# A change to a kernel

A Trainium2 kernel in Tile. Each change is traced through the code before it is run; then its result is given, and at the end why.

## The inputs

From the reference program:

~~~python
D_MODEL = 1024
BATCH = 1
SEQ = 512
DEPTH = 1
SB_HEADS = 8
SB_HEAD_DIM = 64
SB_WIDTH = SB_HEADS * SB_HEAD_DIM
SB_BLOCK = 128
GLA_HEADS = 4
GLA_DK = 64
GLA_DV = 128
GLA_KW = GLA_HEADS * GLA_DK
GLA_VW = GLA_HEADS * GLA_DV
GLA_RANK = 16
GLA_TAU = 16.0
GLA_CHUNK = 64
D_FF = 2816
CONV_WIDTH = 3
EPS = 1e-6
IN_SIZES = (SB_WIDTH, SB_WIDTH, SB_WIDTH,
            GLA_KW, GLA_KW, GLA_VW, GLA_VW,
            GLA_RANK,
            D_MODEL, D_MODEL)
IN_TOTAL = sum(IN_SIZES)
DEPTH_2 = 2
GRID_W = 64
POOL_WINDOWS = (2, 4, 8, 16)
N_POOL_GROUPS = 4
POOL_GROUP_DIM = D_MODEL // 8
POOL_DIM = N_POOL_GROUPS * POOL_GROUP_DIM
ATT_HEADS = 8
ATT_KV_HEADS = 2
ATT_HEAD_DIM = D_MODEL // 16
ATT_Q_DIM = ATT_HEADS * ATT_HEAD_DIM
ATT_KV_DIM = ATT_KV_HEADS * ATT_HEAD_DIM
Q_BLOCK = 128
ROPE_THETA = 10000.0
EVEN_IN_DIM = POOL_DIM + ATT_Q_DIM + 2 * ATT_KV_DIM
EVEN_MIX_DIM = POOL_DIM + ATT_Q_DIM
MLSTM_HEADS = 8
MLSTM_QK_DIM = D_MODEL // 16
N_GATES = 4 * MLSTM_HEADS
def setup_inputs(seed=0):
    out = dict(first_inputs(seed))
    for name, value in second_inputs(seed + 1).items():
        if name != "x":
            out[name + "_2"] = value
    return out
def setup_inputs(seed=0):
    import zlib
    import numpy as np
    out = dict(_drawn_inputs(seed))
    spreads = {}
    factors = {'norm_mix_g': 2.862,
     'b_gate': 8.0,
     'b_alpha': 3.321,
     'gla_norm_g': 7.572,
     'norm_ffn_g': 3.556,
     'conv_b': 8.0,
     'ev_b_pool_2': 5.955,
     'ev_q_gain_2': 8.0,
     'ev_k_gain_2': 8.0,
     'od_conv_b_2': 24.249}
    for name, (base, spread) in spreads.items():
        noise = np.random.default_rng([zlib.crc32(name.encode()), seed]).standard_normal(out[name].shape)
        drawn = base * np.exp(spread * noise) if base else spread * noise
        out[name] = __import__('jax').numpy.asarray(drawn.astype(out[name].dtype))
    for name, factor in factors.items():
        out[name] = (out[name] * factor).astype(out[name].dtype)
    return out
~~~

## The kernel

This version passes the check below. Parts that the changes do not touch are left out, as marked.

~~~python
from contextlib import ExitStack
import numpy as np
import concourse.bass as bass
import concourse.tile as tile
from concourse import mybir
from concourse._compat import with_exitstack
F32 = mybir.dt.float32
F32R = mybir.dt.float32r
U32 = mybir.dt.uint32
AF = mybir.ActivationFunctionType
ALU = mybir.AluOpType
AX = mybir.AxisListType
P = 128
D = 1024
T = 512
KC = D // P
TB = T // P
FF = 2816
NF = FF // P
EPS = 1e-6
# ... lines 21 to 26 stand in the diff
def _k_major(units, key, src, layer, cols, kc=KC):
    for k in range(0, kc, 2):
        units.append(((key, k // 2), src, layer, [(kk * P, cols) for kk in (k, k + 1)]))
def _columns(units, key, src, layer, cols, kc=KC):
    units.append((key, src, layer, [(k * P, cols) for k in range(kc)]))
def _ffn_units(units, name, a, g, o):
    for half, (i0, i1) in enumerate(HALVES):
        for i in range(i0, i1):
            if half == 0 and i < 2:
                if i == 0:
                    for k in range(0, KC, 2):
# ... lines 38 to 42 left out
                        units.append(((name, "first", k // 2), None, None, bl))
                continue
# ... lines 45 to 51 stand in the diff
    u = []
# ... lines 53 to 63 stand in the diff
    for n in range(KC):
        for j in range(2):
# ... lines 66 to 80 left out
    for n in range(KC):
        c = _r(n * P, n * P + P)
        bl = [(k * P, c) for k in range(4)]
        for g in range(4):
            bl.append((np.concatenate([512 + 64 * h + _r(0, 64) for h in (g, 4 + g)]), c))
# ... lines 86 to 92 stand in the diff
    _k_major(u, ("ov", 1), "od_w_in_2", 0, _r(1536, 2048))
    for p in range(4):
# ... lines 95 to 102 left out
PLAN = plan()
def _blocks(unit):
    key, src, layer, bl = unit
    for b in bl:
        yield b if len(b) == 4 else (b[0], b[1], src, layer)
WIDTHS = [sum(len(b[1]) for b in _blocks(u)) for u in PLAN]
# ... lines 109 to 111 left out
    for unit, off, width in zip(PLAN, OFFS, WIDTHS):
        v = tape[off * P:(off + width) * P].reshape(P, width)
        c0 = 0
# ... lines 115 to 134 left out
    for name, (c0, c) in PCOL.items():
# ... lines 136 to 153 left out
    rot = np.zeros((P, P))
# ... lines 155 to 166 left out
        lo, hi = np.clip(t - w // 2, 0, T), np.clip(t + w - w // 2, 0, T)
        ic.append(np.tile((1.0 / (hi - lo))[None, :], (P, 1)))
    c["icount"] = np.concatenate(ic, 1)
    scan = np.ones((P, T))
# ... lines 171 to 173 left out
def chunk_mask():
    i = np.arange(P)
    m = (i[:, None] <= i[None, :]) & (i[:, None] // 64 == i[None, :] // 64)
    return np.tile(m.astype(np.uint32), (1, 4))
CONST = constants()
COFF, _n = {}, 0
# ... lines 180 to 190 stand in the diff
            i = self.n_raw
            w = WIDTHS[i]
# ... lines 193 to 197 left out
    def split(self, upto):
        while self.n_split < min(upto, len(PLAN)):
# ... lines 200 to 211 stand in the diff
        assert PLAN[i][0] == key, (PLAN[i][0], key)
# ... lines 213 to 227 stand in the diff
            psum.pop("stack").close()
            psum.clear()
        st = ExitStack()
# ... lines 231 to 245 stand in the diff
        c0 = PCOL[name][0] + i
        return pt[rows, c0:c0 + n]
    def const_tile(pool, name, rows=P, tag=None):
        c0, w = COFF[name]
# ... lines 250 to 256 stand in the diff
    V.memset(epst, EPS)
    def rounded(pool, src, name):
        t = pool.tile(list(src.shape), F32R, name=f"r_{name}", tag=f"r_{name}")
        V.tensor_copy(out=t, in_=src)
        return t
    W = Stream(nc, tape, raw_p, spl_p)
    W.load(4)
    xh = [pers.tile([P, T], F32R, name=f"xh{c}") for c in range(KC)]
    xl = [pers.tile([P, T], F32R, name=f"xl{c}") for c in range(KC)]
    mod = [pers.tile([P, 48], F32, name=f"mod{l}") for l in range(2)]
    mraw = [pers.tile([P, 48], F32, name=f"mraw{l}") for l in range(2)]
    def mm3(ps, w, x, start, stop):
# ... lines 269 to 279 stand in the diff
    def split_ps(src, hi, lo, scale=1.0):
        A.activation(out=hi, in_=src, func=AF.Copy, scale=scale)
        if scale == 1.0:
            V.tensor_tensor(out=lo, in0=src, in1=hi.bitcast(F32), op=ALU.subtract)
        else:
            V.scalar_tensor_tensor(out=lo, in0=src, scalar=scale, in1=hi.bitcast(F32), op0=ALU.mult, op1=ALU.subtract)
    def rms_scale(ps, name):
        r = tmp.tile([P, T], F32, name=name, tag="rstd")
        A.activation(out=r, in_=ps, func=AF.Ln, bias=epst[:, 0:1])
        A.activation(out=r, in_=r, func=AF.Exp, scale=-0.5)
# ... lines 290 to 292 left out
    def sigmoid_sb(out, in_):
        A.activation(out=out, in_=in_, func=AF.Exp, scale=-1.0)
        A.activation(out=out, in_=out, func=AF.Ln, bias=1.0)
# ... lines 296 to 371 stand in the diff
        cbt = pool.tile([P, D], F32, name="cbt", tag="adaw", bufs=3)
        nc.scalar.dma_start(out=cbt, in_=cb)
        A.activation(out=scb, in_=cbt, func=AF.Silu)
        return scb
    def ada_steps(n, pool, scb):
        for _ in range(min(n, len(ada_q))):
# ... lines 378 to 382 left out
            if j == 47:
                V.tensor_tensor(out=mod[l], in0=mraw[l], in1=pc("ada_b_2", 48 * l, 48), op=ALU.add)
# ... lines 385 to 391 stand in the diff
            scb = condition(pool) if ada_q else None
            gh = [big.tile([P, T], F32R, name=f"gh{i}") for i in range(11)]
            gl = [big.tile([P, T], F32R, name=f"gl{i}") for i in range(11)]
            for half, (i0, i1) in enumerate(HALVES):
# ... lines 396 to 402 stand in the diff
                        project(pa, W.get((name, "a", i)))
                        project(pg, W.get((name, "g", i)))
# ... lines 405 to 430 stand in the diff
    for c in range(4, 8):
        oh[c], ol[c] = osp.tile([P, T], F32R, name=f"oh{c}"), osp.tile([P, T], F32R, name=f"ol{c}")
    gla = mixc.enter_context(ExitStack())
# ... lines 434 to 458 stand in the diff
        V.tensor_scalar(out=a, in0=ps, scalar1=pc("b_alpha", c), scalar2=None, op0=ALU.add)
        V.tensor_scalar(out=e, in0=a, scalar1=-80.0, scalar2=None, op0=ALU.max)
        A.activation(out=e, in_=e, func=AF.Exp, scale=-1.0)
        A.activation(out=e, in_=e, func=AF.Ln, bias=1.0)
        V.scalar_tensor_tensor(out=a, in0=e, scalar=-1.0, in1=a, op0=ALU.mult, op1=ALU.min)
        cum = g2.tile([P, T], F32, name="cum", tag="g_t2")
        V.tensor_tensor_scan(out=cum, data0=scanm, data1=a, initial=0.0, op0=ALU.mult, op1=ALU.add)
# ... lines 466 to 468 left out
        A.activation(out=eq, in_=cum, func=AF.Exp, scale=1.0 / 16.0)
        A.activation(out=ei, in_=cum, func=AF.Exp, scale=-1.0 / 16.0)
        c3 = cum.rearrange("p (n c) -> p n c", c=64)
        V.tensor_tensor(out=ee.rearrange("p (n c) -> p n c", c=64), in0=c3[:, :, 63:64].to_broadcast([P, 8, 64]),
                        in1=c3, op=ALU.subtract)
        A.activation(out=ee, in_=ee, func=AF.Exp, scale=1.0 / 16.0)
# ... lines 475 to 480 stand in the diff
        project(ps, W.get(("gq", c)))
        t = gE[c][0]
        V.scalar_tensor_tensor(out=t, in0=ps, scalar=0.125, in1=gE[c][0], op0=ALU.mult, op1=ALU.mult)
        gq.append(t)
    for c in range(2):
        ps = bank("ps_gk")
        project(ps, W.get(("gk", c)))
        t = gE[c][1]
        V.tensor_tensor(out=t, in0=ps, in1=gE[c][1], op=ALU.mult)
        gki.append(t)
# ... lines 491 to 510 stand in the diff
            return dss[n % 2][rows, (n // 2) * P:(n // 2 + 1) * P]
# ... lines 512 to 517 left out
        for n in range(7):
            if n == 0:
                V.tensor_copy(out=st[:, 1, :], in_=ds(n))
            else:
                V.scalar_tensor_tensor(out=st[:, n + 1, :], in0=st[:, n, :], scalar=gE[c][3][:, n:n + 1], in1=ds(n),
                                       op0=ALU.mult, op1=ALU.add)
# ... lines 524 to 530 stand in the diff
            am = attm[hd % 2]
            V.copy_predicated(out=am, mask=cmk, data=at)
            po = bank("ps_go", "g")
            for b in range(TB):
                s = slice(b * P, b * P + P)
                PE.matmul(po[:, s], gv[b][:, hd * P:(hd + 1) * P], am[:, s], start=True, stop=False)
                for n in (2 * b, 2 * b + 1):
                    q = slice(64 * n, 64 * n + 64)
# ... lines 539 to 556 stand in the diff
    rc = {}
    for k in ("negtri", "negones", "strict"):
        rc[k] = rounded(sp1, const_tile(sp1, k), k)
    rc["ident"] = rounded(sp1, cn["ident"], "ident")
# ... lines 561 to 573 stand in the diff
            z = [bank("ps_z", "z") for _ in range(3)]
# ... lines 575 to 606 left out
            for j in range(4):
                o, t0 = SBJ[j]
# ... lines 609 to 618 stand in the diff
    yh = [bp.tile([P, T], F32R, name=f"yh{c}") for c in range(KC)]
    yl = [bp.tile([P, T], F32R, name=f"yl{c}") for c in range(KC)]
    for n in range(KC):
# ... lines 622 to 628 left out
        u = W.get(("br", n))
# ... lines 630 to 649 stand in the diff
        V.scalar_tensor_tensor(out=c[:, 1:], in0=pa[:, :T - 1], scalar=pc("conv_w", 22 + i), in1=c[:, 1:],
                               op0=ALU.mult, op1=ALU.add)
        V.scalar_tensor_tensor(out=c[:, 2:], in0=pa[:, :T - 2], scalar=pc("conv_w", i), in1=c[:, 2:],
                               op0=ALU.mult, op1=ALU.add)
# ... lines 654 to 683 stand in the diff
    ropes = ev.enter_context(ExitStack())
    ep = ropes.enter_context(tc.tile_pool(name="ep", bufs=1, side="right"))
# ... lines 686 to 692 stand in the diff
        A.activation(out=t[:, PAD:T + PAD], in_=ps, func=AF.Copy)
# ... lines 694 to 709 stand in the diff
        split_sb(t, hi, lo)
    table("natural_log_exp_and_others")
    ekh, ekl = e1.tile([P, T], F32R, name="ekh"), e1.tile([P, T], F32R, name="ekl")
    ps = bank("ps_ek")
# ... lines 714 to 718 left out
    ps = bank("ps_ev")
# ... lines 720 to 726 stand in the diff
        for kv in range(2):
# ... lines 728 to 732 left out
        ps = bank("ps_eq")
# ... lines 734 to 736 left out
    for g, w in enumerate(POOL_W):
# ... lines 738 to 747 left out
        V.tensor_tensor(out=t, in0=cur[:, o:o + T], in1=icount[:, g * T:(g + 1) * T], op=ALU.mult)
        V.tensor_tensor(out=t, in0=t, in1=ups[g][:, PAD:PAD + T], op=ALU.subtract)
# ... lines 750 to 762 stand in the diff
    for g in range(4):
        po = bank("ps_eo", "o")
        for kv in range(2):
# ... lines 766 to 784 left out
                    PE.transpose(pt_ps[:, tb * P:(tb + 1) * P], ptile[tb][:, sb * P:(sb + 1) * P], cn["ident"])
                split_ps(pt_ps, pth[sb], ptl[sb])
            for sb in range(TB):
                mm3(po, (evh[sb][:, kv, :], evl[sb][:, kv, :]), (pth[sb], ptl[sb]),
# ... lines 789 to 802 stand in the diff
    def up1(pool, i, pa, pg, gh, gl):
        c = pool.tile([P, T], F32, name="cv", tag="cv")
# ... lines 805 to 824 stand in the diff
            for i in range(4):
# ... lines 826 to 840 stand in the diff
                        op0=ALU.add)
        V.tensor_scalar(out=ge, in0=gf, scalar1=-80.0, scalar2=None, op0=ALU.max)
        A.activation(out=ge, in_=ge, func=AF.Exp, scale=-1.0)
        A.activation(out=ge, in_=ge, func=AF.Ln, bias=1.0)
        V.scalar_tensor_tensor(out=gf, in0=ge, scalar=-1.0, in1=gf, op0=ALU.mult, op1=ALU.min)
# ... lines 846 to 855 left out
        V.tensor_tensor(out=gi, in0=gi, in1=cums, op=ALU.subtract)
# ... lines 857 to 859 left out
        V.scalar_tensor_tensor(out=cums, in0=cums, scalar=-1.0, in1=mx, op0=ALU.mult, op1=ALU.subtract)
        V.tensor_scalar(out=mx, in0=mx, scalar1=-1.0, scalar2=None, op0=ALU.mult)
# ... lines 862 to 866 left out
        for tb in range(TB):
# ... lines 868 to 873 left out
        ones = o1.tile([P, P], F32R, name="ones")
# ... lines 875 to 881 stand in the diff
            PE.matmul(ps, sel[:R, j:j + 1].to_broadcast([R, P]), gr_[nm][i], start=(i == 0), stop=(i == 1))
# ... lines 883 to 885 left out
    outs = {}
# ... lines 887 to 893 stand in the diff
                return pc("od_conv_w_2", 8 * i + c)
# ... lines 895 to 904 left out
            hi, lo = o2.tile([P, T], F32R, name=what + "h", tag=what + "h"), o2.tile([P, T], F32R, name=what + "l", tag=what + "l")
            split_sb(t, hi, lo)
            qk.append((hi, lo))
        (qh, ql), (kh, kl) = qk
# ... lines 909 to 917 stand in the diff
                mb = spread("m", 32 * d + hd)
# ... lines 919 to 936 left out
            for d in range(2):
# ... lines 938 to 955 left out
                hs.append(em)
# ... lines 957 to 963 stand in the diff
                                   op0=ALU.mult, op1=ALU.mult)
# ... lines 965 to 983 stand in the diff
        "xT": np.ascontiguousarray(inp["x"][0].T.reshape(KC, P, T)),
# ... lines 985 to 1007 left out
~~~

## The check

Each version is built for the chip and then run in the instruction-level simulator with its race detector on. The run must end, and the outputs must be finite and agree with the reference within bounds. A version can fail by a data race, a semaphore race, a deadlock, NaN or inf, wrong values, a read of memory that it has not written, or a refusal by the build. The simulator fills memory that was never written with NaN and refuses most reads of bytes that still belong to an earlier tile. Tile gives a tile its slot at its first write; tiles of one tag take their slots in the order in which the code first writes them, while other ready work may be reordered; a deadlock over slots is found when the kernel is built.

## Change 1, to the kernel above

~~~diff
--- before.py
+++ after.py
@@ -21,6 +21,8 @@
 NEG = -1e30
 POOL_W = (2, 4, 8, 16)
 HALVES = ((0, 11), (11, 22))
+ALL = slice(0, T)
+HV = (slice(0, T // 2), slice(T // 2, T))
 DEINT = np.concatenate([np.arange(0, 64, 2), np.arange(1, 64, 2)])
 def _r(a, b):
     return np.arange(a, b)
@@ -45,7 +47,7 @@
             for what, (s, l, c) in (("a", a), ("g", g)):
                 _columns(units, (name, what, i), s, l, _r(c + i * P, c + i * P + P))
         for n in range(KC):
-            for part, (f0, f1) in enumerate(((i0, i0 + 6), (i0 + 6, i1))):
+            for part, (f0, f1) in enumerate(((i0, i0 + 8), (i0 + 8, i1))):
                 units.append(((name, "o", half, n, part), o[0], o[1],
                               [(f * P, _r(n * P, n * P + P)) for f in range(f0, f1)]))
 def plan():
@@ -53,11 +55,11 @@
     _k_major(u, "gr", "w_in", 0, _r(2560, 3072))
     _k_major(u, "gv", "w_in", 0, _r(2048, 2560))
     _columns(u, "ga", "w_in", 0, _r(3072, 3088))
+    _k_major(u, "sv", "w_in", 0, _r(1024, 1536))
     for i in range(2):
         _columns(u, ("gq", i), "w_in", 0, _r(1536 + i * P, 1664 + i * P))
     for i in range(2):
         _columns(u, ("gk", i), "w_in", 0, _r(1792 + i * P, 1920 + i * P))
-    _k_major(u, "sv", "w_in", 0, _r(1024, 1536))
     for i in range(4):
         _columns(u, ("sq", i), "w_in", 0, _r(i * P, i * P + P))
         _columns(u, ("sk", i), "w_in", 0, _r(512 + i * P, 640 + i * P))
@@ -86,7 +88,7 @@
         u.append((("eo", n), "ev_w_out_2", 0, bl))
     _ffn_units(u, "f1", ("ffn_w1_2", 0, 0), ("ffn_w3_2", 0, 0), ("ffn_w2_2", 0))
     _k_major(u, ("ov", 0), "od_w_in_2", 0, _r(1024, 1536))
-    gc = -np.ones(104, int)
+    gc = -np.ones(P, int)
     for h in range(8):
         gc[h], gc[32 + h], gc[64 + h], gc[96 + h] = 3072 + h, 3072 + 16 + h, 3072 + 8 + h, 3072 + 24 + h
     _columns(u, "og", "od_w_in_2", 0, gc)
@@ -180,11 +182,18 @@
 for _name, _a in CONST.items():
     COFF[_name] = (_n, _a.shape[1])
     _n += _a.shape[1]
+class Weights:
+    def __init__(self, parts):
+        self.parts = parts
+    def __call__(self, c0, w=P):
+        hi, lo = self.parts[c0 // 512]
+        c0 %= 512
+        return hi[:, c0:c0 + w], lo[:, c0:c0 + w]
 class Stream:
     def __init__(self, nc, tape, raw, split, ahead=(4, 2)):
         self.nc, self.tape, self.raw_pool, self.pool = nc, tape, raw, split
         self.ahead = ahead
-        self.raws, self.parts = {}, {}
+        self.raws, self.units = {}, {}
         self.n_raw = self.n_split = self.n = 0
     def load(self, upto):
         while self.n_raw < min(upto, len(PLAN)):
@@ -200,12 +209,15 @@
             i = self.n_split
             self.load(i + 1)
             raw = self.raws.pop(i)
-            w = WIDTHS[i]
-            hi = self.pool.tile([P, w], F32R, name="whi", tag="whi")
-            lo = self.pool.tile([P, w], F32R, name="wlo", tag="wlo")
-            self.nc.scalar.activation(out=hi, in_=raw, func=AF.Copy)
-            self.nc.vector.tensor_tensor(out=lo, in0=raw, in1=hi.bitcast(F32), op=ALU.subtract)
-            self.parts[i] = (hi, lo)
+            parts = []
+            for c0 in range(0, WIDTHS[i], 512):
+                w = min(512, WIDTHS[i] - c0)
+                hi = self.pool.tile([P, w], F32R, name="whi", tag="whi")
+                lo = self.pool.tile([P, w], F32R, name="wlo", tag="wlo")
+                self.nc.scalar.activation(out=hi, in_=raw[:, c0:c0 + w], func=AF.Copy)
+                self.nc.vector.tensor_tensor(out=lo, in0=raw[:, c0:c0 + w], in1=hi.bitcast(F32), op=ALU.subtract)
+                parts.append((hi, lo))
+            self.units[i] = Weights(parts)
             self.n_split += 1
     def get(self, key):
         i = self.n
@@ -213,15 +225,16 @@
         self.load(i + self.ahead[0])
         self.split(i + self.ahead[1])
         self.n += 1
-        return self.parts.pop(i)
+        return self.units.pop(i)
 @with_exitstack
 def tile_two_blocks(ctx, tc, tape, xT, par, ada, cb, w_up, const, cmask, out, stop=None):
     nc = tc.nc
     V, A, G, PE = nc.vector, nc.scalar, nc.gpsimd, nc.tensor
     pers = ctx.enter_context(tc.tile_pool(name="pers", bufs=1))
     raw_p = ctx.enter_context(tc.tile_pool(name="raw", bufs=3))
-    spl_p = ctx.enter_context(tc.tile_pool(name="spl", bufs=3))
+    spl_p = ctx.enter_context(tc.tile_pool(name="spl", bufs=8))
     tmp = ctx.enter_context(tc.tile_pool(name="tmp", bufs=2))
+    psr = ctx.enter_context(tc.tile_pool(name="psr", bufs=2, space=bass.MemoryType.PSUM))
     psum = {}
     def banks(**kinds):
         if psum:
@@ -231,15 +244,17 @@
         psum["stack"] = st
         psum["pool"] = st.enter_context(tc.tile_pool(name="ps", bufs=1, space=bass.MemoryType.PSUM))
         psum["kinds"] = kinds
-        assert sum(kinds.values()) <= 8
+        assert sum(kinds.values()) <= 6
     def bank(name, kind="p"):
-        kind = kind if kind in psum["kinds"] else "p"
+        if kind == "r":
+            return psr.tile([P, T], F32, name=name, tag="r")
         return psum["pool"].tile([P, T], F32, name=name, tag=kind, bufs=psum["kinds"][kind])
     ctx.callback(lambda: psum.pop("stack").close())
-    banks(p=4, g=4)
+    banks(p=6)
     h = [pers.tile([P, T], F32, name=f"h{c}") for c in range(KC)]
-    for c in range(KC):
-        nc.gpsimd.dma_start(out=h[c], in_=xT[c])
+    for tk in HV:
+        for c in range(KC):
+            (nc.sync if c % 2 else nc.scalar).dma_start(out=h[c][:, tk], in_=xT[c, :, tk])
     pt = pers.tile([P, NPC], F32, name="pt")
     nc.scalar.dma_start(out=pt, in_=par)
     def pc(name, i=0, n=1, rows=slice(0, P)):
@@ -250,7 +265,7 @@
         t = pool.tile([rows, w], F32, name=f"c_{name}", tag=tag or f"c_{name}")
         nc.scalar.dma_start(out=t, in_=const[:rows, c0:c0 + w])
         return t
-    cn = {k: const_tile(pers, k) for k in ("mean_v", "mean_h", "ident", "rot")}
+    cn = {k: const_tile(pers, k) for k in ("mean_v", "ident")}
     mean1, powers, epst = (pers.tile([P, n], F32, name=k) for k, n in (("mean1", 1), ("powers", TB), ("epst", 1)))
     V.memset(mean1, 1.0 / D)
     V.memset(powers, -0.5)
@@ -269,11 +284,9 @@
         PE.matmul(ps, w[0], x[0], start=start, stop=False)
         PE.matmul(ps, w[0], x[1], start=False, stop=False)
         PE.matmul(ps, w[1], x[0], start=False, stop=stop)
-    def wcol(u, k, w=P, m=P):
-        return u[0][:, k * w:k * w + m], u[1][:, k * w:k * w + m]
-    def project(ps, u, w=P, m=P, n=KC, x=None):
+    def project(ps, u, w=P, n=KC, x=None):
         for k in range(n):
-            mm3(ps, wcol(u, k, w, m), (xh[k], xl[k]) if x is None else x[k], k == 0, k == n - 1)
+            mm3(ps, u(k * w, w), (xh[k], xl[k]) if x is None else x[k], k == 0, k == n - 1)
     def split_sb(src, hi, lo):
         A.activation(out=hi, in_=src, func=AF.Copy)
         V.tensor_tensor(out=lo, in0=src, in1=hi.bitcast(F32), op=ALU.subtract)
@@ -296,76 +309,91 @@
         A.activation(out=out, in_=out, func=AF.Exp, scale=-1.0)
     class SquareSum:
         def __init__(self, g=None):
-            self.g, self.n, self.acc = g, 0, None
-        def add(self, c):
-            if c == 0:
-                if self.g is None:
-                    sq = tmp.tile([P, T], F32, name="sqa", tag="sqa", bufs=1)
-                else:
-                    sq = tmp.tile([P, T], F32, name="sqag", tag="rstd")
+            self.g = g
+            if g is None:
+                self.acc = tmp.tile([P, T], F32, name="sqa", tag="sqa", bufs=1)
             else:
-                sq = tmp.tile([P, T], F32, name="sq", tag="sq")
-            if self.g is None:
-                A.activation(out=sq, in_=h[c], func=AF.Square)
+                self.acc = tmp.tile([P, T], F32, name="sqag", tag="rstd")
+        def add(self, c, tk=ALL):
+            sq = self.acc if c == 0 else tmp.tile([P, T], F32, name="sq", tag="sq")
+            A.activation(out=sq[:, tk], in_=h[c][:, tk], func=AF.Square,
+                         scale=1.0 if self.g is None else self.g[:, c:c + 1])
+            if c == KC - 1:
+                self.last = sq
+            elif c:
+                V.tensor_tensor(out=self.acc[:, tk], in0=self.acc[:, tk], in1=sq[:, tk], op=ALU.add)
+        def mean(self, ps, c0, tk):
+            n = (tk.stop - tk.start) // P
+            for i in range(n):
+                t = slice(tk.start + i * P, tk.start + i * P + P)
+                PE.matmul(ps[:, c0 + i:c0 + i + 1], self.acc[:, t], mean1, start=True, stop=False)
+                PE.matmul(ps[:, c0 + i:c0 + i + 1], self.last[:, t], mean1, start=False, stop=True)
+            m = tmp.tile([P, n], F32, name="msq", tag="msq", bufs=4)
+            V.tensor_scalar(out=m, in0=ps[:, c0:c0 + n], scalar1=EPS, scalar2=None, op0=ALU.add)
+            return m
+        def scale(self, tk):
+            m = self.mean(bank("ps_ms", "r"), 0, tk)
+            G.tensor_tensor(out=m, in0=m, in1=powers[:, :m.shape[1]], op=ALU.pow)
+            ps = bank("ps_rs", "r")
+            spread_tokens(m, ps, 0)
+            return ps
+    def spread_tokens(m, ps, c0):
+        for i in range(m.shape[1]):
+            PE.matmul(ps[:, c0 + i * P:c0 + (i + 1) * P], m[:, i:i + 1].to_broadcast([P, P]), cn["ident"],
+                      start=True, stop=True)
+    def normed(rstd, gain, shift, tk):
+        n = tk.stop - tk.start
+        for c in range(KC):
+            t = tmp.tile([P, T], F32, name="xn", tag="xn")[:, :n]
+            V.scalar_tensor_tensor(out=t, in0=h[c][:, tk], scalar=gain[:, c:c + 1], in1=rstd[:, :n],
+                                   op0=ALU.mult, op1=ALU.mult)
+            if shift is None:
+                split_sb(t, xh[c][:, tk], xl[c][:, tk])
             else:
-                A.activation(out=sq, in_=h[c], func=AF.Square, scale=self.g[:, c:c + 1])
-            if c == 0:
-                self.acc = sq
-            elif c < KC - 1:
-                V.tensor_tensor(out=self.acc, in0=self.acc, in1=sq, op=ALU.add)
-            else:
-                self.last = sq
-        def mean(self, name):
-            ps = bank("ps_ms", "g")
-            for tb in range(TB):
-                t = slice(tb * P, tb * P + P)
-                PE.matmul(ps[:, tb:tb + 1], self.acc[:, t], mean1, start=True, stop=False)
-                PE.matmul(ps[:, tb:tb + 1], self.last[:, t], mean1, start=False, stop=True)
-            m = tmp.tile([P, TB], F32, name=name, tag=name, bufs=1)
-            V.tensor_scalar(out=m, in0=ps[:, :TB], scalar1=EPS, scalar2=None, op0=ALU.add)
-            return m
-        def scale(self):
-            m = self.mean("msq")
-            G.tensor_tensor(out=m, in0=m, in1=powers, op=ALU.pow)
-            return spread_tokens(m)
-    def spread_tokens(m):
-        ps = bank("ps_rs", "g")
-        for tb in range(TB):
-            PE.matmul(ps[:, tb * P:(tb + 1) * P], m[:, tb:tb + 1].to_broadcast([P, P]), cn["ident"],
-                      start=True, stop=True)
-        return ps
-    def normed(rstd, gain, shift=None):
-        for c in range(KC):
-            t = tmp.tile([P, T], F32, name="xn", tag="xn")
-            V.scalar_tensor_tensor(out=t, in0=h[c], scalar=gain[:, c:c + 1], in1=rstd, op0=ALU.mult, op1=ALU.mult)
-            if shift is None:
-                split_sb(t, xh[c], xl[c])
-            else:
-                A.activation(out=xh[c], in_=t, func=AF.Identity, bias=shift[:, c:c + 1])
-                V.scalar_tensor_tensor(out=xl[c], in0=t, scalar=shift[:, c:c + 1], in1=xh[c].bitcast(F32),
-                                       op0=ALU.add, op1=ALU.subtract)
-    def natural(key, sink):
+                A.activation(out=xh[c][:, tk], in_=t, func=AF.Identity, bias=shift[:, c:c + 1])
+                V.scalar_tensor_tensor(out=xl[c][:, tk], in0=t, scalar=shift[:, c:c + 1],
+                                       in1=xh[c][:, tk].bitcast(F32), op0=ALU.add, op1=ALU.subtract)
+    def norm_of(ssum, gain, shift=None):
+        return lambda tk: normed(ssum.scale(tk), gain, shift, tk)
+    def natural(key, sink, norm=None):
+        us = [W.get((key, k2)) for k2 in range(KC // 2)]
         pss = [bank("ps_nat") for _ in range(TB)]
-        for k2 in range(KC // 2):
-            u = W.get((key, k2))
-            for kk in range(2):
-                k = 2 * k2 + kk
-                w = (u[0][:, kk * 512:(kk + 1) * 512], u[1][:, kk * 512:(kk + 1) * 512])
-                for tb in range(TB):
+        for i, tk in enumerate(HV) if norm else ((0, ALL),):
+            if norm:
+                norm(tk)
+            for k in range(KC):
+                for tb in range(tk.start // P, tk.stop // P):
                     s = slice(tb * P, tb * P + P)
-                    mm3(pss[tb], (xh[k][:, s], xl[k][:, s]), w, k == 0, k == KC - 1)
+                    mm3(pss[tb], (xh[k][:, s], xl[k][:, s]), us[k // 2]((k % 2) * 512, 512), k == 0, k == KC - 1)
         for tb in range(TB):
             sink(tb, pss[tb])
-    def k_first(get, n=4):
-        pss = [bank("ps_kf") for _ in range(n)]
-        for k2 in range(KC // 2):
-            u = get(k2)
-            for kk in range(2):
-                k = 2 * k2 + kk
-                for j in range(n):
-                    c = kk * 512 + j * P
-                    mm3(pss[j], (u[0][:, c:c + P], u[1][:, c:c + P]), (xh[k], xl[k]), k == 0, k == KC - 1)
+    def k_first(get, norm):
+        us = [get(k2) for k2 in range(KC // 2)]
+        pss = [bank("ps_kf") for _ in range(4)]
+        for tk in HV:
+            norm(tk)
+            for k in range(KC):
+                for j in range(4):
+                    mm3(pss[j][:, tk], us[k // 2]((k % 2) * 512 + j * P), (xh[k][:, tk], xl[k][:, tk]),
+                        k == 0, k == KC - 1)
         return pss
+    def out_product(unit, nb, xs, add, after, by_halves=True):
+        def run(ps, ws, tk):
+            for b in range(nb):
+                mm3(ps, ws[b], (xs[b][0][:, tk], xs[b][1][:, tk]), b == 0, b == nb - 1)
+        n_all = KC - 2 if by_halves else KC
+        for n in range(n_all):
+            ps = bank("ps_o")
+            run(ps, unit(n), ALL)
+            add(n, ps, ALL)
+            after(n, ALL)
+        wss = {n: unit(n) for n in range(n_all, KC)}
+        for tk in HV:
+            for n, ws in wss.items():
+                ps = bank("ps_o")[:, :T // 2]
+                run(ps, ws, tk)
+                add(n, ps, tk)
+                after(n, tk)
     ada_q = [(l, j) for l in range(2) for j in range(48)]
     def condition(pool):
         scb = pool.tile([P, D], F32, name="scb", tag="scb", bufs=1)
@@ -385,7 +413,7 @@
                 for s in (8, 32):
                     V.tensor_scalar(out=mod[l][:, s:s + 8], in0=mod[l][:, s:s + 8], scalar1=1.0, scalar2=None,
                                     op0=ALU.add)
-    def ffn(name, first, up, gated, after):
+    def ffn(name, norm, up, add, after):
         with ExitStack() as c2:
             pool = c2.enter_context(tc.tile_pool(name=f"{name}p", bufs=2))
             big = c2.enter_context(tc.tile_pool(name=f"{name}g", bufs=1))
@@ -396,7 +424,7 @@
                 for i in range(i0, i1):
                     if half == 0 and i < 2:
                         if i == 0:
-                            four = k_first(lambda k2: W.get((name, "first", k2)))
+                            four = k_first(lambda k2: W.get((name, "first", k2)), norm)
                         pa, pg = four[2 * i], four[2 * i + 1]
                     else:
                         pa, pg = bank("ps_a"), bank("ps_g")
@@ -405,26 +433,19 @@
                     up(pool, i, pa, pg, gh[i - i0], gl[i - i0])
                     if name != "f2":
                         ada_steps(2 if half else 3, pool, scb)
-                for n in range(KC):
-                    ps = bank("ps_o")
-                    f = 0
-                    for part, nb in enumerate((6, 5)):
-                        u = W.get((name, "o", half, n, part))
-                        for b in range(nb):
-                            mm3(ps, wcol(u, b), (gh[f], gl[f]), f == 0, f == 10)
-                            f += 1
-                    gated(n, ps)
-                    if half:
-                        after(n)
-    def add_h(n, ps):
-        V.tensor_tensor(out=h[n], in0=ps, in1=h[n], op=ALU.add)
+                def unit(n):
+                    u = [W.get((name, "o", half, n, part)) for part in range(2)]
+                    return [u[f // 8](f % 8 * P) for f in range(11)]
+                out_product(unit, 11, list(zip(gh, gl)), add, after if half else lambda n, tk: None, by_halves=half == 1)
+    def add_h(n, ps, tk):
+        V.tensor_tensor(out=h[n][:, tk], in0=ps, in1=h[n][:, tk], op=ALU.add)
     def dump():
         for c in range(KC):
             nc.sync.dma_start(out=out[c], in_=h[c])
     ssum = SquareSum()
-    for c in range(KC):
-        ssum.add(c)
-    normed(ssum.scale(), pc("norm_mix_g", 0, 8))
+    for tk in HV:
+        for c in range(KC):
+            ssum.add(c, tk)
     mixc = ctx.enter_context(ExitStack())
     osp = mixc.enter_context(tc.tile_pool(name="osp", bufs=1))
     oh, ol = [None] * 8, [None] * 8
@@ -434,25 +455,25 @@
     gp = gla.enter_context(tc.tile_pool(name="gp", bufs=1))
     g2 = gla.enter_context(tc.tile_pool(name="g2", bufs=2))
     sr = [gp.tile([P, T], F32, name=f"sr{c}") for c in range(4)]
-    for c, ps in enumerate(k_first(lambda k2: W.get(("gr", k2)))):
+    for c, ps in enumerate(k_first(lambda k2: W.get(("gr", k2)), norm_of(ssum, pc("norm_mix_g", 0, 8)))):
         if c == 0:
             table("natural_log_exp_and_others")
         sigmoid_sb(sr[c], ps)
         V.tensor_tensor(out=sr[c], in0=ps, in1=sr[c], op=ALU.mult)
     gv = [gp.tile([P, 512], F32, name=f"gv{tb}") for tb in range(TB)]
     natural("gv", lambda tb, ps: A.activation(out=gv[tb], in_=ps, func=AF.Copy))
-    wup = gp.tile([16, 256], F32, name="wup")
+    wup = tmp.tile([16, 256], F32, name="wup", tag="rstd")
     nc.scalar.dma_start(out=wup, in_=w_up)
-    scanm = const_tile(gp, "scan")
+    scanm = const_tile(tmp, "scan", tag="sq")
     cmk = gp.tile([P, T], U32, name="cmk")
     nc.scalar.dma_start(out=cmk, in_=cmask)
-    ga = gp.tile([16, T], F32, name="ga")
+    ga = tmp.tile([16, T], F32, name="ga", tag="xn")
     ps = bank("ps_ga")
-    project(ps[:16, :], W.get("ga"), w=16, m=16)
+    project(ps[:16, :], W.get("ga"), w=16)
     V.tensor_copy(out=ga, in_=ps[:16, :])
     gE = []
     for c in range(2):
-        ps = bank("ps_al", "g")
+        ps = bank("ps_al", "r")
         PE.matmul(ps, wup[:, c * P:(c + 1) * P], ga, start=True, stop=True)
         a = g2.tile([P, T], F32, name="ga_a", tag="g_t1")
         e = g2.tile([P, T], F32, name="ga_e", tag="g_t2")
@@ -475,6 +496,11 @@
         dec = gp.tile([P, 8], F32, name=f"dec{c}")
         V.tensor_copy(out=dec, in_=eq.rearrange("p (n c) -> p n c", c=64)[:, :, 63])
         gE.append((eq, ei, ee, dec))
+    sbs = mixc.enter_context(ExitStack())
+    sbp = sbs.enter_context(tc.tile_pool(name="sbp", bufs=1, side="right"))
+    svh = [sbp.tile([P, 512], F32R, name=f"svh{tb}") for tb in range(TB)]
+    svl = [sbp.tile([P, 512], F32R, name=f"svl{tb}") for tb in range(TB)]
+    natural("sv", lambda tb, ps: split_ps(ps, svh[tb], svl[tb]))
     gq, gki, gke = [], [], []
     for c in range(2):
         ps = bank("ps_gq")
@@ -491,20 +517,28 @@
         t = gE[c][2]
         V.tensor_tensor(out=t, in0=ps, in1=gE[c][2], op=ALU.mult)
         gke.append(t)
-    sbp = mixc.enter_context(tc.tile_pool(name="sbp", bufs=1, side="right"))
-    svh = [sbp.tile([P, 512], F32R, name=f"svh{tb}") for tb in range(TB)]
-    svl = [sbp.tile([P, 512], F32R, name=f"svl{tb}") for tb in range(TB)]
-    natural("sv", lambda tb, ps: split_ps(ps, svh[tb], svl[tb]))
+    banks(p=2, g=4)
+    sqk = []
+    def stick_qk(pair):
+        t = [sbp.tile([P, T], F32R, name=n, tag=n, bufs=2) for n in ("sqh", "sql", "skh", "skl")]
+        kind = "p" if pair < 2 else "r"
+        ps = bank("ps_sq", kind)
+        project(ps, W.get(("sq", pair)))
+        split_ps(ps, t[0], t[1], 0.125)
+        ps = bank("ps_sk", kind)
+        project(ps, W.get(("sk", pair)))
+        split_ps(ps, t[2], t[3])
+        sqk.append(t)
     attm = [gp.tile([P, T], F32, name=f"attm{i}") for i in range(2)]
     for t in attm:
         G.memset(t, 0.0)
     for c in range(2):
-        kt = bank("ps_kt", "g")
+        kt = bank("ps_kt", "r")
         for b in range(TB):
             PE.transpose(kt[:, b * P:(b + 1) * P], gke[c][:, b * P:(b + 1) * P], cn["ident"])
-        kn = g2.tile([P, T], F32, name="kn", tag="kn")
+        kn = gp.tile([P, T], F32, name="kn", tag="kn")
         A.activation(out=kn, in_=kt, func=AF.Copy)
-        st = gp.tile([P, 8, P], F32, name=f"st{c}")
+        st = gp.tile([P, 8, P], F32, name="st", tag="st")
         G.memset(st[:, 0, :], 0.0)
         dss = [bank("ps_ds", "g") for _ in range(2)]
         def ds(n, rows=slice(0, P)):
@@ -524,7 +558,7 @@
         for hh in range(2):
             hd = 2 * c + hh
             r = slice(64 * hh, 64 * hh + 64)
-            at = bank("ps_at", "g")
+            at = bank("ps_at", "r")
             for b in range(TB):
                 s = slice(b * P, b * P + P)
                 PE.matmul(at[:, s], gki[c][r, s], gq[c][r, s], start=True, stop=True)
@@ -539,18 +573,20 @@
                     PE.matmul(po[:, q], st[r, n, :], gq[c][r, q], start=False, stop=(n % 2 == 1))
             sq = g2.tile([P, T], F32, name="gsq", tag="g_t1")
             A.activation(out=sq, in_=po, func=AF.Square)
-            ms = bank("ps_gm", "g")
+            ms = bank("ps_gm", "r")
             PE.matmul(ms, cn["mean_v"], sq, start=True, stop=True)
             rs = rms_scale(ms, "rs_g")
             t = g2.tile([P, T], F32, name="gout", tag="g_t2")
             V.scalar_tensor_tensor(out=t, in0=po, scalar=pc("gla_norm_g", hd), in1=rs, op0=ALU.mult, op1=ALU.mult)
             V.tensor_tensor(out=t, in0=t, in1=sr[hd], op=ALU.mult)
             split_sb(t, oh[4 + hd], ol[4 + hd])
+    stick_qk(0)
+    stick_qk(1)
     gla.close()
     osp2 = mixc.enter_context(tc.tile_pool(name="osp2", bufs=1))
     for c in range(4):
         oh[c], ol[c] = osp2.tile([P, T], F32R, name=f"oh{c}"), osp2.tile([P, T], F32R, name=f"ol{c}")
-    banks(p=1, z=6, o=1)
+    banks(z=5, o=1)
     stick = mixc.enter_context(ExitStack())
     sp1 = stick.enter_context(tc.tile_pool(name="sp1", bufs=1))
     sp2 = stick.enter_context(tc.tile_pool(name="sp2", bufs=2))
@@ -561,13 +597,7 @@
     SBJ = ((0, 0), (512, 128), (1024, 256), (896, 384))
     BANKS = ((0, 512), (512, 512), (1024, 256))
     for pair in range(4):
-        qh, ql, kh, kl = (sp2.tile([P, T], F32R, name=n, tag=n) for n in ("sqh", "sql", "skh", "skl"))
-        ps = bank("ps_sq")
-        project(ps, W.get(("sq", pair)))
-        split_ps(ps, qh, ql, 0.125)
-        ps = bank("ps_sk")
-        project(ps, W.get(("sk", pair)))
-        split_ps(ps, kh, kl)
+        qh, ql, kh, kl = sqk[pair]
         for hh in range(2):
             hd = 2 * pair + hh
             r = slice(64 * hh, 64 * hh + 64)
@@ -609,10 +639,13 @@
                 w = T - t0
                 c = slice(hd * 64, hd * 64 + 64)
                 mm3(po[:64, t0:], (svh[j][:, c], svl[j][:, c]), (ph[:, o:o + w], pl[:, o:o + w]), j == 0, j == 3)
+            if hh == 0 and pair < 2:
+                stick_qk(pair + 2)
             A.activation(out=oh[pair][r, :], in_=po[:64, :], func=AF.Copy)
             V.tensor_tensor(out=ol[pair][r, :], in0=po[:64, :], in1=oh[pair][r, :].bitcast(F32), op=ALU.subtract)
     stick.close()
-    banks(p=8)
+    sbs.close()
+    banks(p=6)
     brc = mixc.enter_context(ExitStack())
     bp = brc.enter_context(tc.tile_pool(name="bp", bufs=1))
     b2 = brc.enter_context(tc.tile_pool(name="b2", bufs=2))
@@ -630,20 +663,20 @@
         for j in range(2):
             ps = bank("ps_br")
             for k in range(4):
-                mm3(ps, wcol(u, 4 * j + k), (oh[4 * j + k], ol[4 * j + k]), k == 0, k == 3)
+                mm3(ps, u((4 * j + k) * P), (oh[4 * j + k], ol[4 * j + k]), k == 0, k == 3)
             V.tensor_tensor(out=sig[j], in0=ps, in1=sig[j], op=ALU.mult)
         G.tensor_tensor(out=sig[0], in0=sig[0], in1=sig[1], op=ALU.add)
         split_sb(sig[0], yh[n], yl[n])
     ssum = SquareSum()
-    for n in range(KC):
-        ps = bank("ps_wo")
-        project(ps, W.get(("wo", n)), x=list(zip(yh, yl)))
-        add_h(n, ps)
-        ssum.add(n)
+    def blocks(key):
+        def unit(n):
+            u = W.get((key, n))
+            return [u(b * P) for b in range(KC)]
+        return unit
+    out_product(blocks("wo"), KC, list(zip(yh, yl)), add_h, ssum.add)
     mixc.close()
     if stop == "mix":
         return dump()
-    normed(ssum.scale(), pc("norm_ffn_g", 0, 8))
     def up0(pool, i, pa, pg, gh, gl):
         c = pool.tile([P, T], F32, name="cv", tag="cv")
         A.activation(out=c, in_=pa, func=AF.Identity, scale=pc("conv_w", 44 + i), bias=pc("conv_b", i))
@@ -654,30 +687,43 @@
         A.activation(out=c, in_=c, func=AF.Gelu_apprx_tanh)
         V.tensor_tensor(out=c, in0=pg, in1=c, op=ALU.mult)
         split_sb(c, gh, gl)
+    norm1 = norm_of(ssum, pc("norm_ffn_g", 0, 8))
     s1, s2 = SquareSum(), SquareSum(pc("norm_final_g", 0, 8))
-    def after0(n):
-        s1.add(n)
-        s2.add(n)
-    ffn("f0", True, up0, add_h, after0)
-    m1, m2 = s1.mean("msq"), s2.mean("msq2")
-    G.tensor_tensor(out=m1, in0=m1, in1=powers, op=ALU.pow)
-    t = tmp.tile([P, TB], F32, name="r1sq", tag="r1sq", bufs=1)
-    V.tensor_tensor(out=t, in0=m1, in1=m1, op=ALU.mult)
-    V.tensor_scalar(out=m2, in0=m2, scalar1=-EPS, scalar2=None, op0=ALU.add)
-    V.tensor_tensor(out=m2, in0=m2, in1=t, op=ALU.mult)
-    V.tensor_scalar(out=m2, in0=m2, scalar1=EPS, scalar2=None, op0=ALU.add)
-    G.tensor_tensor(out=m2, in0=m2, in1=powers, op=ALU.pow)
-    r1 = spread_tokens(m1)
-    for c in range(KC):
-        V.scalar_tensor_tensor(out=h[c], in0=h[c], scalar=pc("norm_final_g", c), in1=r1, op0=ALU.mult, op1=ALU.mult)
+    def after0(n, tk):
+        s1.add(n, tk)
+        s2.add(n, tk)
+    ffn("f0", norm1, up0, add_h, after0)
+    gfs = pers.tile([P, 8], F32, name="gfs")
+    V.tensor_tensor(out=gfs, in0=mod[0][:, 8:16], in1=pc("norm_final_g", 0, 8), op=ALU.mult)
+    def norm2(tk):
+        ps = bank("ps_ms", "r")
+        m1, m2 = s1.mean(ps, 0, tk), s2.mean(ps, 8, tk)
+        pw = powers[:, :m1.shape[1]]
+        G.tensor_tensor(out=m1, in0=m1, in1=pw, op=ALU.pow)
+        t = tmp.tile([P, 2], F32, name="r1sq", tag="r1sq")
+        V.tensor_tensor(out=t, in0=m1, in1=m1, op=ALU.mult)
+        V.tensor_scalar(out=m2, in0=m2, scalar1=-EPS, scalar2=None, op0=ALU.add)
+        V.tensor_tensor(out=m2, in0=m2, in1=t, op=ALU.mult)
+        V.tensor_scalar(out=m2, in0=m2, scalar1=EPS, scalar2=None, op0=ALU.add)
+        G.tensor_tensor(out=m2, in0=m2, in1=pw, op=ALU.pow)
+        V.tensor_tensor(out=m2, in0=m2, in1=m1, op=ALU.mult)
+        ps = bank("ps_rs", "r")
+        spread_tokens(m2, ps, 0)
+        spread_tokens(m1, ps, 256)
+        normed(ps, gfs, mod[0][:, 0:8], tk)
+        for c in range(KC):
+            V.scalar_tensor_tensor(out=h[c][:, tk], in0=h[c][:, tk], scalar=pc("norm_final_g", c), in1=ps[:, 256:],
+                                   op0=ALU.mult, op1=ALU.mult)
     if stop == "first":
+        for tk in HV:
+            norm2(tk)
         return dump()
-    normed(spread_tokens(m2), mod[0][:, 8:16], mod[0][:, 0:8])
     def gated_add(g):
-        def f(n, ps):
-            V.scalar_tensor_tensor(out=h[n], in0=ps, scalar=g[:, n:n + 1], in1=h[n], op0=ALU.mult, op1=ALU.add)
+        def f(n, ps, tk):
+            V.scalar_tensor_tensor(out=h[n][:, tk], in0=ps, scalar=g[:, n:n + 1], in1=h[n][:, tk],
+                                   op0=ALU.mult, op1=ALU.add)
         return f
-    banks(p=4, r=4)
+    banks(p=4, q=2)
     ev = ctx.enter_context(ExitStack())
     e1 = ev.enter_context(tc.tile_pool(name="e1", bufs=1))
     e2 = ev.enter_context(tc.tile_pool(name="e2", bufs=2))
@@ -686,7 +732,7 @@
     ep2 = ropes.enter_context(tc.tile_pool(name="ep2", bufs=2, side="right"))
     PAD = 8
     ups = []
-    for g, ps in enumerate(k_first(lambda k2: W.get(("pu", k2)))):
+    for g, ps in enumerate(k_first(lambda k2: W.get(("pu", k2)), norm2)):
         t = ep.tile([P, T + 2 * PAD], F32, name=f"up{g}")
         G.memset(t[:, :PAD], 0.0)
         G.memset(t[:, T + PAD:], 0.0)
@@ -694,16 +740,17 @@
         ups.append(t)
     cos, sin = const_tile(ep, "cos"), const_tile(ep, "sin")
     icount = const_tile(ep, "icount")
+    mean_h, rot = const_tile(ep, "mean_h"), const_tile(ep, "rot")
     def rope(ps, gain, hi, lo):
         sq = ep2.tile([P, T], F32, name="rsq", tag="rsq")
         A.activation(out=sq, in_=ps, func=AF.Square)
-        ms = bank("ps_rm", "r")
-        PE.matmul(ms, cn["mean_h"], sq, start=True, stop=True)
+        ms = bank("ps_rm", "q")
+        PE.matmul(ms, mean_h, sq, start=True, stop=True)
         rs = rms_scale(ms, "rs_q")
         t = ep2.tile([P, T], F32, name="rqg", tag="rqg")
         V.scalar_tensor_tensor(out=t, in0=ps, scalar=gain, in1=rs, op0=ALU.mult, op1=ALU.mult)
-        pr = bank("ps_rr", "r")
-        PE.matmul(pr, cn["rot"], t, start=True, stop=True)
+        pr = bank("ps_rr", "q")
+        PE.matmul(pr, rot, t, start=True, stop=True)
         V.tensor_tensor(out=sq, in0=pr, in1=sin, op=ALU.mult)
         G.tensor_tensor(out=t, in0=t, in1=cos, op=ALU.mult)
         V.tensor_tensor(out=t, in0=t, in1=sq, op=ALU.add)
@@ -720,7 +767,7 @@
     for tb in range(TB):
         s = slice(tb * P, tb * P + P)
         for k in range(KC):
-            mm3(ps[:, s], (xh[k][:, s], xl[k][:, s]), wcol(u, k), k == 0, k == KC - 1)
+            mm3(ps[:, s], (xh[k][:, s], xl[k][:, s]), u(k * P), k == 0, k == KC - 1)
     for tb in range(TB):
         G.memset(evh[tb].bitcast(F32), 0.0)
         G.memset(evl[tb].bitcast(F32), 0.0)
@@ -750,13 +797,13 @@
         th, tl = ep2.tile([P, T], F32R, name="pldh", tag="pldh"), ep2.tile([P, T], F32R, name="pldl", tag="pldl")
         split_sb(t, th, tl)
         ps = bank("ps_wp")
-        mm3(ps, wcol(u, g), (th, tl), True, True)
+        mm3(ps, u(g * P), (th, tl), True, True)
         t = ep2.tile([P, T], F32, name="pld", tag="pld")
         V.tensor_scalar(out=t, in0=ps, scalar1=pc("ev_b_pool_2", g), scalar2=pc("ev_pool_scale_2", g),
                         op0=ALU.add, op1=ALU.mult)
         split_sb(t, xh[g], xl[g])
     ropes.close()
-    banks(s=3, t=3, o=2)
+    banks(s=2, t=2, o=2)
     at = ev.enter_context(ExitStack())
     a2 = at.enter_context(tc.tile_pool(name="a2", bufs=2))
     a3 = at.enter_context(tc.tile_pool(name="a3", bufs=3))
@@ -789,14 +836,9 @@
                     kv == 0 and sb == 0, kv == 1 and sb == TB - 1)
         split_ps(po, xh[4 + g], xl[4 + g])
     at.close()
-    banks(p=8)
+    banks(p=6)
     ssum = SquareSum()
-    add = gated_add(mod[0][:, 16:24])
-    for n in range(KC):
-        ps = bank("ps_ew")
-        project(ps, W.get(("eo", n)))
-        add(n, ps)
-        ssum.add(n)
+    out_product(blocks("eo"), KC, list(zip(xh, xl)), gated_add(mod[0][:, 16:24]), ssum.add)
     ev.close()
     if stop == "even":
         return dump()
@@ -805,20 +847,19 @@
         A.activation(out=c, in_=pa, func=AF.Silu)
         V.tensor_tensor(out=c, in0=pg, in1=c, op=ALU.mult)
         split_sb(c, gh, gl)
-    normed(ssum.scale(), mod[0][:, 32:40], mod[0][:, 24:32])
+    norm3 = norm_of(ssum, mod[0][:, 32:40], mod[0][:, 24:32])
     ssum = SquareSum()
-    ffn("f1", True, up1, gated_add(mod[0][:, 40:48]), ssum.add)
+    ffn("f1", norm3, up1, gated_add(mod[0][:, 40:48]), ssum.add)
     if stop == "evenffn":
         return dump()
-    normed(ssum.scale(), mod[1][:, 8:16], mod[1][:, 0:8])
-    banks(p=5, g=3)
+    banks(p=4, g=2)
     od = ctx.enter_context(ExitStack())
     o1 = od.enter_context(tc.tile_pool(name="o1", bufs=1))
     heads = od.enter_context(tc.tile_pool(name="heads", bufs=1))
     def by_head(n):
         return [heads.tile([P, T], F32R, name=f"{n}{p}", tag=f"head{n}{p}") for p in "hl"]
     ov = [None] * 8
-    def values(half):
+    def values(half, norm=None):
         for i in range(4):
             ov[4 * half + i] = by_head(4 * half + i)
         def sink(tb, ps):
@@ -826,15 +867,15 @@
                 hi, lo = ov[4 * half + i]
                 s = slice(tb * P, tb * P + P)
                 split_ps(ps[:, i * P:(i + 1) * P], hi[:, s], lo[:, s])
-        natural(("ov", half), sink)
-    values(0)
+        natural(("ov", half), sink, norm)
+    values(0, norm_of(ssum, mod[1][:, 8:16], mod[1][:, 0:8]))
     table("natural_log_exp_and_others")
     gr_ = {}
     with ExitStack() as gs:
         gpool = gs.enter_context(tc.tile_pool(name="gpool", bufs=1))
         R = 40
         ps = bank("ps_og", "g")
-        project(ps[:104, :], W.get("og"), w=104, m=104)
+        project(ps, W.get("og"))
         gi, gf, ge = (gpool.tile([R, T], F32, name=n) for n in ("gi", "gf", "ge"))
         V.tensor_scalar(out=gi, in0=ps[0:R, :], scalar1=pc("od_gate_b_2", rows=slice(0, R)), scalar2=None, op0=ALU.add)
         V.tensor_scalar(out=gf, in0=ps[64:64 + R, :], scalar1=pc("od_gate_b_2", rows=slice(64, 64 + R)), scalar2=None,
@@ -875,7 +916,7 @@
         V.tensor_copy(out=ones, in_=onef)
     o2 = od.enter_context(tc.tile_pool(name="o2", bufs=2))
     values(1)
-    banks(p=1, s=2, b=2, n=3)
+    banks(s=2, b=1, n=3)
     def spread(nm, j):
         ps = bank("ps_sp", "b")
         for i in range(2):
@@ -887,7 +928,7 @@
     for pair in range(4):
         qk = []
         for what, c in (("oq", pair), ("ok", 4 + pair)):
-            ps = bank("ps_oqk")
+            ps = bank("ps_oqk", "r")
             project(ps, W.get((what, pair)))
             t = o2.tile([P, T], F32, name="ocv", tag="ocv")
             def tap(i):
@@ -909,9 +950,9 @@
         for hh in range(2):
             hd = 2 * pair + hh
             r = slice(64 * hh, 64 * hh + 64)
-            ps = bank("ps_oo")
+            ps = bank("ps_oo", "r")
             project(ps, W.get(("oo", hd)))
-            so = o2.tile([P, T], F32, name="so", tag="so")
+            so = o2.tile([P, T], F32, name="so", tag="so", bufs=1)
             sigmoid_sb(so, ps)
             E = []
             for d in range(2):
@@ -957,7 +998,7 @@
             G.tensor_tensor(out=hs[0], in0=hs[0], in1=hs[1], op=ALU.add)
             sq = tmp.tile([P, T], F32, name="osq", tag="sq")
             A.activation(out=sq, in_=hs[0], func=AF.Square)
-            ms = bank("ps_om", "n")
+            ms = bank("ps_om", "b")
             PE.matmul(ms, cn["mean_v"], sq, start=True, stop=True)
             rs = rms_scale(ms, "rs_o")
             V.scalar_tensor_tensor(out=sq, in0=hs[0], scalar=pc("od_head_gain_2", hd), in1=rs,
@@ -965,19 +1006,14 @@
             V.tensor_tensor(out=sq, in0=sq, in1=so, op=ALU.mult)
             outs[hd] = by_head(hd)
             split_sb(sq, *outs[hd])
-    banks(p=8)
+    banks(p=6)
     ssum = SquareSum()
-    add = gated_add(mod[1][:, 16:24])
-    for n in range(KC):
-        ps = bank("ps_ow")
-        project(ps, W.get(("ow", n)), x=outs)
-        add(n, ps)
-        ssum.add(n)
+    out_product(blocks("ow"), KC, outs, gated_add(mod[1][:, 16:24]), ssum.add)
     od.close()
     if stop == "odd":
         return dump()
-    normed(ssum.scale(), mod[1][:, 32:40], mod[1][:, 24:32])
-    ffn("f2", True, up1, gated_add(mod[1][:, 40:48]), lambda n: nc.sync.dma_start(out=out[n], in_=h[n]))
+    ffn("f2", norm_of(ssum, mod[1][:, 32:40], mod[1][:, 24:32]), up1, gated_add(mod[1][:, 40:48]),
+        lambda n, tk: nc.sync.dma_start(out=out[n, :, tk], in_=h[n][:, tk]))
 def layouts(inp):
     return {
         "tape": pack_tape(inp),
~~~

### Trace

1. Hunks in order.
   - Constants `ALL`, `HV` (0:256 and 256:512).
   - `_ffn_units`: out parts become 8+3 blocks. `plan`: `sv` moves before `gq`; `gc` grows from 104 to 128.
   - `Weights`/`Stream`: splits in 512-column parts, tags `whi`, `wlo`, pool `spl` 8 slots.
   - New PSUM pool `psr` (2 banks, tag `r`); `banks` limited to 6; `h` loaded by halves on sync and scalar.
   - `mean_h` and `rot` leave `pers`; `wcol` is replaced by `u(c0, w)`.
   - `SquareSum` gains `tk`; `scale`, `mean`, `normed`, `spread_tokens` work per half; tags `sqa`, `rstd`, `sq`, `msq`.
   - `natural`, `k_first` fetch four units, then run per half (`natural` only when it is given a norm); with `by_halves`, `out_product` does its last two blocks by halves.
   - `ffn` and the initial sum take `tk`; GLA scratch (`wup`, `scanm`, `ga`) goes to `tmp` tags; `sv` is earlier; `stick_qk` prefetches with bufs=2.
   - `norm2` merges two norms per half; even and odd blocks get new bank kinds; the output DMA takes `tk`, so its last two blocks go by halves.

2. Weight indices. An `o` unit has parts f0..f0+8 and f0+8..f0+11. `u[f // 8](f % 8 * P)`: f=0 gives unit 0 column 0; f=7 gives column 896, part 1 offset 384; f=8 gives unit 1 column 0; f=10 gives column 256 of a 384-wide part. In `k_first`, k=3, j=2 gives `us[1](768)`, part 1, offset 256. `ga` is 128 wide, w=16, last offset 112. All stay inside their parts, and no slice crosses 512.

3. Does prefetching four units over-fill `spl`? Units of `k_first` are 1024 wide, so 8 parts fill 8 slots. The fourth get runs `split(i + 2)`, so one further unit needs slots 9 and 10. Those writes wait for matmuls of unit 0, written later in the code. The matmuls need only parts already placed, four `p` banks and `xh`, `xl`; the norm takes `r`, `msq`, `sq`, `xn`. None of these is behind the ninth part in its own tag, and other ready work may be reordered ahead. No cycle closes. `out_product` by halves holds at most 2×3 parts in the FFN and 2×2 elsewhere.

4. Does `stick_qk(pair + 2)` deadlock? It is written during hh=0 of the pair, with bufs=2, so `sqh` of pair 2 waits for the hh=1 readers of pair 0. Those readers need `z` and `o` banks and stick scratch; the prefetch holds `r` banks and weights only. The waiting splits can be passed by the hh=1 work. No cycle appears in the printed lines.

5. PSUM groups by halves. `k_first` on pss[j] runs k=0..7 over columns 0:256 with start and stop, then 256:512 with a new start. The Trainium skill's PSUM page says a first matmul clears the written bits of the whole bank on the quadrants, but not data; the first half's group has ended by then, so its sums survive. In `norm2`, columns 0 to 1 and 8 to 9 of one bank are groups closed one after another. Bank totals: 6 plus 2 in `psr` makes 8.

6. Closures. `norm_of(ssum, ...)` binds the object as a parameter, so the later `ssum = SquareSum()` in f1 leaves norm3 with the old sum. The new `acc` is only named early; its slot comes at its first write. This holds.

7. Now `SquareSum.add` by halves. Who writes the bytes that `mean` reads? The start-up code is

   `for tk in HV: for c in range(KC): ssum.add(c, tk)`.

   - tk=0:256, c=0: `sq = self.acc`, writes acc[:, 0:256].
   - c=1: a new `sq` tile, [:, 0:256] written and added into acc. c=2..6 likewise, each a fresh tile.
   - c=7: a seventh `sq` tile, [:, 0:256] written, `self.last = sq`.
   - tk=256:512, c=0: acc[:, 256:512], same acc tile, good.
   - c=1..6: six more `sq` tiles, second half only.
   - c=7: the fourteenth `sq` tile, only [:, 256:512] written, and again `self.last = sq`.

   The assignment replaces the first half's tile; there is one `last`, not one per half.

8. When is the first half's mean formed? `norm_of` gives a lambda, called in `k_first` as `norm(tk)` for tk=0:256, after both trips of step 7. `mean` then runs, with i=0, t=0:128:

   `PE.matmul(ps[:, c0 + i:c0 + i + 1], self.last[:, t], mean1, start=False, stop=True)`.

   `self.last` is the fourteenth tile, whose columns 0:128 were never written through it. With i=1, t=128:256, the same. The tag `sq` has two slots: tiles count 0..13, so tile 13 is in slot 1, where tile 5 (c=6 of the first half) and earlier ones left bytes in 0:256. These bytes are another tile's data. The first-half c=7 squares were in tile 6, slot 0, already reused. No line copies that half over.

9. Is it repeated elsewhere? `out_product` ends with `for tk in HV: for n, ws in wss.items()` calling `after(7, tk)`, so `last` is overwritten the same way before norm1, norm2 (s1 and s2), norm3 and the odd norms. The second half's mean always matches its tile; the first half's never does. The fault is on every schedule, since it is fixed by which Python object is held.

10. Remaining places. `wup`, `scanm` and `ga` sit in `rstd`, `sq` and `xn`, first written after the first norm's readers in code order. `mean_h` and `rot` are loaded from `const` before `rope` uses them. `r1sq` is [P, 2], matching two-token-block halves. In `norm2`, `ps[:, 256:]` is the r1 spread, written by `spread_tokens(m1, ps, 256)` first. `G.tensor_tensor` operands are SBUF only. Bank kind `b` drops to 1 in the odd block; the lines that consume `spread`'s results are left out, so this is not settled. The SBUF total cannot be formed from the printed lines.

11. Weighing. Nothing printed makes the build refuse or deadlock. The certain fault is the first half's `self.last[:, t]`, met at the very first norm, before any projection. It reads columns that the tile never wrote and that hold another tile's bytes, so the simulator is expected to refuse that read, ahead of any comparison of values.

Verdict before the run: it reads memory that it has not written, or goes out of bounds (chance of passing: 3 in 100).

### Result

The version failed with a data race.

~~~text
RaceCondition: Single-core race (core 0)
READ(sq_178) without proper synchronization with prior op WRITE(sq_157) which is Activation instruction #23, but this READ is only synchronized with Activation instructions through #21.
Prior Instruction I-158 : ACT Activation wait:S[DVE_49]>=9 out=[dt.float32@sq_157_set:[[512, 128], [1, 256]]] in=[dt.float32@h7_80_set:[[512, 128], [1, 256]], 0, 1, 0] func=ActivationFunctionType.Square  update:S[Activation_49]++1
Current Instruction I-253 :  PE Matmult out=[dt.float32@ps_ms_251_set:[[512, 128], [1, 1]]] in=[dt.float32@mean1_103_set:[[1, 128], [1, 1]], dt.float32@sq_178_set:[[512, 128], [1, 128]]] start_tensor_calc=False stop_tensor_calc=True tile_size=(128, 128) tile_position=(0, 0) 
~~~

## Trying a fix

Steps 7 and 8 found it: `self.last` keeps only the second half's c=7 tile. That is `sq_178`, read by I-253; `sq_157`, written by I-158 from `h7_80`, is the replaced first-half tile, apparently in that slot. Step 8 placed it in the other one. Step 9's callers share the class.

~~~diff
--- before.py
+++ after.py
@@ -319,7 +319,5 @@
             A.activation(out=sq[:, tk], in_=h[c][:, tk], func=AF.Square,
                          scale=1.0 if self.g is None else self.g[:, c:c + 1])
-            if c == KC - 1:
-                self.last = sq
-            elif c:
+            if c:
                 V.tensor_tensor(out=self.acc[:, tk], in0=self.acc[:, tk], in1=sq[:, tk], op=ALU.add)
         def mean(self, ps, c0, tk):
@@ -327,6 +325,5 @@
             for i in range(n):
                 t = slice(tk.start + i * P, tk.start + i * P + P)
-                PE.matmul(ps[:, c0 + i:c0 + i + 1], self.acc[:, t], mean1, start=True, stop=False)
-                PE.matmul(ps[:, c0 + i:c0 + i + 1], self.last[:, t], mean1, start=False, stop=True)
+                PE.matmul(ps[:, c0 + i:c0 + i + 1], self.acc[:, t], mean1, start=True, stop=True)
             m = tmp.tile([P, n], F32, name="msq", tag="msq", bufs=4)
             V.tensor_scalar(out=m, in0=ps[:, c0:c0 + n], scalar1=EPS, scalar2=None, op0=ALU.add)
~~~

Each half's eighth square now enters `acc`, and `mean` reads only columns of `acc` written by `add`. No tile is added, and no `sq` slot is held across the halves; keeping two last tiles would let `s1` and `s2` fill both slots. The sum's rounding order changes slightly. The build went through before, so the main risk is a later race or wrong value that this first message hid. Chance of passing: 82 in 100.

The patched version passed the check.

The run confirms that folding each half's eighth square into `acc` clears the race and keeps the outputs within bounds; the patched version was not run on a chip. It cures the fault. It gives up the separate last square, which reached TensorE without the VectorE add; the c=7 add now precedes the half's mean. Other callers share `SquareSum`, so no further place needs mending.

## Why change 1 failed

The deciding rule, that a read must be ordered after the write of its bytes, comes from the message. The Trainium skill's architecture page says that engines synchronize only through semaphores, so a chip is exposed too. The shared bytes probably hold the very squares wanted, so a chip run might look right by luck. Before the change `sq` was written over all T columns, so one last tile sufficed.

The trace in hindsight. Steps 7 and 8 reached the real lines, but step 11 named the wrong first failure. It assumed that bytes with no writer under their tile meet the stale-byte refusal, and never asked what orders TensorE behind the earlier owner's ScalarE write. For tile 6 nothing in the printed code does: no instruction reads that tile, slot reuse orders only the later tile's own ScalarE write, and the read in 0:128 overlaps no write of that later tile. Had the earlier owner been tile 5, as step 8 took it, its write would have been ordered: the add into `acc` reads tile 5, and the matmul on `acc` just before waits for that add.

Step 8 took slots to alternate. Slots come from a free pool, and tile 6, having no reader at all, can be freed early (likely the reason that tile 13 took its slot). Thus "These bytes are another tile's data" is true, but of tile 6, not tile 5. Step 9's repeats in later norms were never reached by the failing run.

To carry over. When a whole-row reduction is split into halves, check that what is kept in an attribute still holds each half when its reader comes, either as one tile into which both halves are written, as `acc` is, or as one tile per half. If a read covers columns that its tile never wrote, also ask what orders it after the slot's previous writer on another engine, since a race can be reported first.
